# A change to a kernel

A Trainium2 kernel in Tile. Each change is traced through the code before it is run; then its result is given, and at the end why.

## The inputs

From the reference program:

~~~python
D_MODEL = 1024
BATCH = 1
SEQ = 128
DEPTH = 1
DEC_BATCH = 1
DEC_SEQ = 512
PAST_LEN = 256
GRID_W = 64
ML_HEADS = 4
ML_HEAD_DIM = D_MODEL // ML_HEADS
ML_WIDTH = ML_HEADS * ML_HEAD_DIM
DA_HEADS = 8
DA_HEAD_DIM = D_MODEL // (2 * DA_HEADS)
DA_V_DIM = 2 * DA_HEAD_DIM
DA_QK_WIDTH = 2 * DA_HEADS * DA_HEAD_DIM
DA_WIDTH = DA_HEADS * DA_V_DIM
D_FF = 2816
N_MOD = 9
N_GATE_COLS = 4 * ML_HEADS
CHUNK = 128
Q_BLOCK = 128
ROPE_BASE = 10000.0
EPS = 1e-6
IN_SIZES = (ML_WIDTH, ML_WIDTH, ML_WIDTH, ML_WIDTH, N_GATE_COLS,
            DA_QK_WIDTH, DA_QK_WIDTH, DA_WIDTH, D_MODEL, D_MODEL)
D_IN = 4 * ML_WIDTH + N_GATE_COLS + 2 * DA_QK_WIDTH + DA_WIDTH + 2 * D_MODEL
kernel_name = 'diffusion_hybrid_mlstm_diffattn_step'
~~~

The reference program's inputs, by name, type and shape:

~~~text
x_prompt: float32 [1, 128, 1024]
x_sample: float32 [1, 512, 1024]
c: float32 [1, 1024]
cache_k: float32 [1, 1, 256, 8, 2, 64]
cache_v: float32 [1, 1, 256, 8, 128]
state_C: float32 [1, 1, 2, 4, 256, 256]
state_n: float32 [1, 1, 2, 4, 256]
state_m: float32 [1, 1, 2, 4]
c_ctx: float32 [1024]
w_ada: float32 [1, 1024, 9216]
b_ada: float32 [1, 9216]
g_norm: float32 [1, 3, 1024]
ffn1_w1: float32 [1, 1024, 2816]
ffn1_w3: float32 [1, 1024, 2816]
ffn1_w2: float32 [1, 2816, 1024]
ffn2_w1: float32 [1, 1024, 2816]
ffn2_w3: float32 [1, 1024, 2816]
ffn2_w2: float32 [1, 2816, 1024]
w_in: float32 [1, 1024, 9232]
b_gate: float32 [1, 16]
g_qn: float32 [1, 64]
g_kn: float32 [1, 64]
lam_q1: float32 [1, 64]
lam_k1: float32 [1, 64]
lam_q2: float32 [1, 64]
lam_k2: float32 [1, 64]
g_sub: float32 [1, 128]
g_mh: float32 [1, 4, 256]
w_br_m: float32 [1, 1024, 1024]
w_br_d: float32 [1, 1024, 1024]
w_out: float32 [1, 1024, 1024]
~~~

## The kernel

This version passes the check below. Parts that the changes do not touch are left out, as marked.

~~~python
from contextlib import ExitStack, contextmanager
import concourse.bass as bass
import concourse.tile as tile
from concourse import mybir
from concourse._compat import with_exitstack
F32 = mybir.dt.float32
F32R = mybir.dt.float32r
BF16 = mybir.dt.bfloat16
AF = mybir.ActivationFunctionType
ALU = mybir.AluOpType
AX = mybir.AxisListType
PSUM = bass.MemoryType.PSUM
# ... lines 13 to 19 left out
KT = D // 128
# ... lines 21 to 26 left out
def tile_trunk(ctx: ExitStack, tc: tile.TileContext, a: dict):
# ... lines 28 to 68 left out
    rawp = ctx.enter_context(tc.tile_pool(name="raw", bufs=2))
    wp = ctx.enter_context(tc.tile_pool(name="wring", bufs=2))
# ... lines 71 to 73 left out
    def dma(out, in_):
        ins = nc.sync.dma_start(out=out, in_=in_)
        if in_order[0]:
            tc.keep_in_program_order(ins)
        return ins
    def load(pool, shape, src, **kw):
        t = pool.tile(shape, F32, **kw)
        dma(t, src)
        return t
    right = ExitStack()
    ntmp = right.enter_context(tc.tile_pool(name="ntmp", bufs=1, side="right"))
    def residual():
        stack = ExitStack()
        pool = stack.enter_context(tc.tile_pool(name="x1", bufs=1, side="right", reuse_waits="tile"))
# ... lines 88 to 108 left out
    def half(hf):
        return slice(hf * HALF, (hf + 1) * HALF)
    def load_raw(src):
        return load(rawp, [128, 2048], src, tag="raw", name="raw")
    def split_into(h, lo, src, raw=None):
        raw = load_raw(src) if raw is None else raw
# ... lines 115 to 117 left out
    def split_w(src, pool=None, tag="w", raw=None):
        p = pool or wp
        h = p.tile([128, 2048], F32R, tag=tag + "H", name="wH")
        lo = p.tile([128, 2048], F32R, tag=tag + "L", name="wL")
        return split_into(h, lo, src, raw)
    def mm3(ps, lh, ll, rh, rl, first, last):
        mm(ps, lh, rh, start=first, stop=False)
        mm(ps, lh, rl, start=False, stop=False)
        mm(ps, ll, rh, start=False, stop=last)
# ... lines 127 to 129 left out
        def tile(self, shape, dtype, tag, name):
            i = self.order.pop(0)
            self.order.append(i)
            return self.pool.tile(shape, dtype, tag=f"b{i}", name=name)
# ... lines 134 to 137 left out
    def rstd_of(pool, ss, inv_n, shape, tag, bufs=1, ytag=None, ybufs=1):
# ... lines 139 to 165 left out
            ps = psum.tile([128, 512], F32, tag="mm", name="ps_ss")
# ... lines 167 to 171 left out
            pool.tile([128, KT, T], F32R, tag="hH", name="hH"),
            pool.tile([128, KT, T], F32R, tag="hL", name="hL"),
# ... lines 174 to 190 left out
        return psum.tile([128, 512], F32, tag="mm", name="ps_f")[:, :HALF]
    class Granule:
        def __init__(self, nk, fetch):
            self.nk, self.fetch = nk, fetch
        def load(self):
            self.raw = rawp.tile([128, 2048], F32, tag="raw", name="raw")[:, : 512 * self.nk].rearrange("p (k n) -> p k n", n=256)
            self.loaded = self.fetch(self.raw)
            return self.loaded
        def two(self, pool, tag, n, bufs):
            return [pool.tile([128, n], F32R, tag=tag + c, name="w" + tag, bufs=bufs)[:, : n // 4 * self.nk] for c in "HL"]
        def parts(self, fp):
            nk, raw = self.nk, self.raw
            lo, hi = raw[:, :, 0:128], raw[:, :, 128:256]
# ... lines 204 to 245 left out
    class Winograd:
        begun = None
        def operand_sums(self, pair):
# ... lines 249 to 268 left out
            def low(i, r):
                kh, hf = places[i][0]
                ks = slice(2 * r, 2 * r + 2)
                next_of_vec(SS[i][:, 1, ks], a[r][kh][hf], SS[i][:, 0, ks].bitcast(F32), ALU.subtract)
# ... lines 273 to 277 left out
            def of(*todo):
# ... lines 279 to 290 left out
        def copy_of(self, p, tag, bufs=1, **kw):
# ... lines 292 to 434 left out
            def f(raw):
                n = b1 - b0
                for h in range(2):
                    ins = dma(raw[:, h * n : (h + 1) * n], self.w2[b0:b1, :, h, 256 * j : 256 * j + 256].rearrange("b p n -> p b n"))
                return ins.ins
# ... lines 440 to 630 left out
    class Columns:
        def __init__(self, n):
            self.todo, self.then, self.next, self.left = list(range(n)), {}, [], [8] * (n // 8)
        def place(self, n, csil, load, ahead=2):
            self.n, self.csil, self.load, self.ahead = n, csil, load, ahead
            self.fetch()
# ... lines 637 to 640 left out
        def tile(self, behind=None):
            self.n -= 1
            n, (raw, junk) = self.todo.pop(0), self.next.pop(0)
            ct = 16 + n
            with ExitStack() as st:
                if behind is not None:
                    st.enter_context(tc.issue_after(behind.ins))
                for v in range(2):
                    placed(vec.tensor_tensor_reduce(
                        out=junk, in0=raw, in1=self.csil[:, v, :], op0=ALU.mult, op1=ALU.add, scale=1.0, scalar=0.0,
                        accum_out=mod[:, ct, v : v + 1],
                    ))
            self.fetch()
            m = n // 8
            self.left[m] -= 1
            if self.left[m] == 0:
                j = slice(16 + 8 * m, 24 + 8 * m)
                tt(vec, mod[:, j, :], mod[:, j, :], b_ada[:, j, None].to_broadcast([128, 8, 2]), ALU.add)
                if m in self.then:
                    self.then[m]()
# ... lines 661 to 663 left out
    with ExitStack() as ph:
        fp = ph.enter_context(tc.tile_pool(name="ffn1", bufs=1))
        psum = Banks(ph.enter_context(tc.tile_pool(name="ps1", bufs=1, space=PSUM)))
# ... lines 667 to 674 left out
        class Opening:
# ... lines 676 to 678 left out
            def load(self, k):
                self.raw[k] = load(fp, [128, 2048], a["w_ada_k"][k], tag=("s1", "s2", "s4", "SO")[k % 4], name="raw_a")
            def bank(self, i, name):
                order, psum.order = psum.order, [i]
                t = psum.tile([128, 512], F32, tag="mm", name=name)
# ... lines 684 to 726 left out
                ps = psum.tile([128, 512], F32, tag="mm", name="ps_a")
# ... lines 728 to 740 left out
                ps = psum.tile([128, 512], F32, tag="mm", name="ps_at")
# ... lines 742 to 746 left out
            def norm(self, hf, d):
                c0 = hf * HALF
                h, lo = hs.hh(d, hf)
# ... lines 750 to 758 left out
        raws = [rawp.tile([128, 2048], F32, tag="raw", name="raw") for _ in range(2)]
# ... lines 760 to 771 left out
        def step(ps, k, hf, between=None):
            h, lo = hs.hh(k, hf)
# ... lines 774 to 790 left out
        psum.order = [4, 5, 6]
# ... lines 792 to 815 left out
        psum.order = [0, 1, 2, 3, 4, 5, 6, 7]
        first = acc()
        psum.order = [4, 5, 6]
# ... lines 819 to 857 left out
        psum.order = [4, 5, 6, 7, 0, 1, 2, 3]
# ... lines 859 to 876 left out
        def whole_units(w, gate, order):
            for f, hf in order:
                p = acc_tile(psum)
                for k in range(KT):
                    mm3(p, w.w(0, k, f), w.w(1, k, f), *hs.hh(k, hf), k == 0, k == KT - 1)
# ... lines 882 to 897 left out
        def load_columns(src):
            raw = ada_p[0].tile([128, D], F32, tag="raw", name="raw_a", bufs=2)
            nc.gpsimd.dma_start(out=raw, in_=src)
            return raw, ada_p[1]
        ada = ExitStack()
        ada_p = []
        def begin_columns():
            with tc.issue_after(hs.work[1][0].split_at):
                fourth()
            x_stack.close()
            pool = ada.enter_context(tc.tile_pool(name="ada", bufs=1, side="right", reuse_waits="tile"))
            csil = pool.tile([128, 2, D], F32, name="csil")
            dma(csil, a["c_rows"].partition_broadcast(128))
# ... lines 911 to 913 left out
            columns.place(11, csil, load_columns)
        box = {}
        places = []
        def add_pair(g):
            ps = slice(2 * g, 2 * g + 2)
# ... lines 919 to 922 left out
        def freed():
                t = hp.tile([128, 2, 2, 4, HALF], F32, tag="hL", name="ada").rearrange("p a b c n -> p (a b c n)")
                raws[:] = [t[:, :D], t[:, D : 2 * D]]
                junks[0] = t[:, 2 * D : 2 * D + D // 2].bitcast(BF16)
                columns.place(4, places[0], load_columns_down)
        def modulation(i, at):
            adds(i, at)
            if i < 20:
# ... lines 931 to 934 left out
                elif at and i == 18:
                    csil = fp.tile([128, 2, D], F32, tag="gB", name="csil")
                    places.append(csil)
                    dma(csil, csil_dram.partition_broadcast(128))
                    ada.close()
                    box["x"] = residual()
            elif at or 20 < i < 24 or i >= 28:
                if (i, at) == (20, 1):
# ... lines 943 to 946 left out
                    raws.insert(0, raws.pop())
                    junks[:] = [g[:, 2 * D :].bitcast(BF16)]
                    columns.place(9, places[0], load_columns_down, 4)
                for _ in range(TILES.get((i, at), 0)):
                    columns.tile(hs.at_vec)
        raws, junks = [], []
        def load_columns_down(src):
            raws.append(raws.pop(0))
            nc.gpsimd.dma_start(out=raws[0], in_=src)
# ... lines 956 to 960 left out
        def to_mixing(d, hf):
# ... lines 962 to 964 left out
            if d % 2:
                dma(x_dram[:, d - 1 : d + 1, half(hf)], box["x"][1][:, d - 1 : d + 1, half(hf)])
# ... lines 967 to 969 left out
        def norm2(psum, hf):
            rs = stats[hf].rstd(psum)
            xa, (hH, hL), shift = box["x"][1], hh2, m_of(3)
            for g in range(4):
                xs = xa[:, 2 * g : 2 * g + 2, half(hf)]
                tt(vec, xs, xs, rs[:, None, :].to_broadcast([128, 2, HALF]), ALU.mult)
                for d in (2 * g, 2 * g + 1):
                    for s0, s1, j in SEGS[hf]:
                        xd, sc, sh = xa[:, d, s0:s1], scale[:, 1, d, j : j + 1], shift[:, d, j : j + 1]
                        act(hH[:, d, s0:s1], xd, AF.Identity, scale=sc, bias=sh)
# ... lines 980 to 983 left out
                ins = tt(vec, hL[:, 2 * g : 2 * g + 2, half(hf)], xs, hH[:, 2 * g : 2 * g + 2, half(hf)].bitcast(F32), ALU.subtract)
# ... lines 985 to 991 left out
    hH, hL = hh2
    def tok_unit(psum, w, i, evac):
        wh, wl = w
        p = psum.tile([128, 512], F32, tag="mm", name="ps_t")
        p = p[:, :256]
        tok = slice(i * 128, (i + 1) * 128)
        for k in range(KT):
            mm3(p, hH[:, k, tok], hL[:, k, tok], wh[:, k * 256 : (k + 1) * 256], wl[:, k * 256 : (k + 1) * 256], k == 0, k == KT - 1)
        evac(p, i)
    def tok_group(psum, jobs, between):
        ps = [psum.tile([128, 512], F32, tag="mm", name="ps_t")[:, :256] for _ in jobs]
        for k in range(KT):
            for ((wh, wl), i, _), p in zip(jobs, ps):
                tok = slice(i * 128, (i + 1) * 128)
                mm3(p, hH[:, k, tok], hL[:, k, tok], wh[:, k * 256 : (k + 1) * 256], wl[:, k * 256 : (k + 1) * 256], k == 0, k == KT - 1)
            between(k)
        for (_, i, evac), p in zip(jobs, ps):
            evac(p, i)
    def feat_unit(psum, w, mt, hf, evac, z=None):
        cs = half(hf)
        p = psum.tile([128, 512], F32, tag="mm", name="ps_p")
# ... lines 1013 to 1015 left out
        evac(p, mt, hf)
    def feat_step(p, w, mt, cs, z, k):
        wh, wl = w
        zH, zL = z[k] if z else (hH[:, k], hL[:, k])
        col = k * 256 + mt * 128
        mm3(p, wh[:, col : col + 128], wl[:, col : col + 128], zH[:, cs], zL[:, cs], k == 0, k == KT - 1)
    class Fill:
        def __init__(self):
            self.q = []
# ... lines 1025 to 1037 stand in the diff
        def low(self):
            if self.lows:
                self.lows.pop(0)()
                return True
        def prefetch(self, i):
            self.high(i)
# ... lines 1044 to 1068 stand in the diff
            for _ in range(n):
                self.one()
        def pace(self, us, slots):
            self.due, self.rate = 0.0, us / slots
        def slot(self, least=1, weight=1.0):
            self.due += self.rate * weight
            while self.q and (least > 0 or self.due > 1.4):
                self.one()
                least -= 1
        def drain(self, keep=0):
            while len(self.q) > keep:
# ... lines 1080 to 1085 stand in the diff
        ]
    aT_dram = dp.tile([128, KT, T], F32, name="aT_dram")
    zT_dram = dp.tile([128, KT, T], F32, name="zT_dram")
    v_dram = dp.tile([4, 128, 5, 256], F32, name="v_dram")
    o_dram = dp.tile([128, KT, T], F32, name="o_dram")
    gm_dram = dp.tile([128, KT, T], F32, name="gm_dram")
# ... lines 1092 to 1097 left out
    mix = ctx.enter_context(ExitStack())
    gq_p = mix.enter_context(tc.tile_pool(name="mlgate", bufs=1))
    ident = load(gq_p, [128, 128], a["ident"], name="ident")
    identr = gq_p.tile([128, 128], F32R, name="identr")
    vec.tensor_copy(identr, ident)
    cols = gq_p.tile([128, 5, 4, 8], F32, name="cols")
# ... lines 1104 to 1111 stand in the diff
        wgH = wide_p.tile([128, KT, 128], F32R, tag="BH", name="wgH", bufs=2)
        wgL = wide_p.tile([128, KT, 128], F32R, tag="BL", name="wgL", bufs=2)
        act(wgH, raw, AF.Copy)
        tt(vec, wgL, raw, wgH.bitcast(F32), ALU.subtract)
        ps = ps_s.tile([128, 1536], F32, tag="sc", name="ps_g")
        def step(hf, k):
            cs = half(hf)
            mm3(ps[:, 512 * hf : 512 * hf + HALF], wgH[:, k, :], wgL[:, k, :], hH[:, k, cs], hL[:, k, cs], k == 0, k == KT - 1)
        return ps, step
    def gate_rows(gt, ps):
# ... lines 1122 to 1126 left out
        for hf in range(2):
            cs = half(hf)
# ... lines 1129 to 1151 left out
        for d0, fl in ((0, False), (32, True)):
            r = slice(d0, d0 + 4)
# ... lines 1154 to 1160 left out
        for t, srcs in ((Ml, M), (bl, b)):
            vec.tensor_copy(t[0:32], srcs[0:32, 127::128])
            vec.tensor_copy(t[32:64], srcs[32:64, 0::128])
# ... lines 1164 to 1196 left out
    def gate_cols():
        j, Q = Q_at[0]
        for i0, n in ((0, 4), (4, 1)):
            p = psum.tile([128, 4, 128], F32, tag="mm", name="ps_c")
            for i in range(n):
                tr(p[:, i, :], Q[:, (i0 + i) * 128 : (i0 + i + 1) * 128], ident)
            vec.tensor_copy(
                cols[:, i0 : i0 + n, 2 * j : 2 * j + 2, :].rearrange("p i q (d h) -> p i (q d) h", d=2),
# ... lines 1205 to 1213 stand in the diff
        sq = rope_place("q")
        act(sq, raw, AF.Square)
        ss = rope_p[0].tile([128, 20], F32, tag="ss", name="ss", bufs=2)
        vec.tensor_reduce(out=ss, in_=sq.rearrange("p t (g d) -> p (t g) d", d=64), axis=AX.X, op=ALU.add)
        rs = rstd_of(rope_p[0], ss, 1.0 / 64, [128, 20], "qk")
# ... lines 1219 to 1234 left out
    def project_q(pr, now=lambda f: f()):
        def make():
            q_tok[pr] = t = (ap if pr % 2 else qk).tile([128, 5, 256], F32, tag="qtok", name="q_tok")
            def evac(p, i):
                act(t[:, i, :], p, AF.Copy)
                if i == 4:
                    now(lambda: qk_norm_rope(t, tabs[0]))
            return evac
        return a["w_dq"][pr], make
    def project_k(pr, now=lambda f: f()):
        def make():
            t = (ap if pr % 2 else qk).tile([128, 5, 256], F32, tag="ktok", name="k_tok")
            k_tok[pr] = t
            def evac(p, i):
                act(t[:, i, :], p, AF.Copy)
                def whole():
                    qk_norm_rope(t, tabs[1])
                    nc.sync.dma_start(out=a["new_k"][:, pr * 256 : (pr + 1) * 256], in_=t[:, 4, :])
                if i == 4:
                    now(whole)
            return evac
        return a["w_dk"][pr], make
    def project_v(pr):
        def make():
            v_tok[pr] = t = ap.tile([128, 7, 256], F32, tag="vtok", name="v_tok", bufs=2)
            nc.sync.dma_start(out=t[:, 4:6, :], in_=a["cache_v"][:, :, pr * 256 : (pr + 1) * 256])
            def evac(p, i):
                act(t[:, i if i < 4 else 6, :], p, AF.Copy)
                if i == 4:
                    nc.sync.dma_start(out=a["new_v"][:, pr * 256 : (pr + 1) * 256], in_=t[:, 6, :])
            return evac
        return a["w_dv"][pr], make
    class Head:
        def __init__(self, hd):
            self.hd = hd
            self.pr, self.h = divmod(hd, 2)
# ... lines 1271 to 1274 left out
        def pack_queries(self):
            hs = slice(self.h * 128, (self.h + 1) * 128)
            qv = q_tok[self.pr][:, :, hs].rearrange("p t (c d) -> p t c d", c=2)
# ... lines 1278 to 1280 left out
        def pack_keys(self):
            hs = slice(self.h * 128, (self.h + 1) * 128)
            kv = self.kv = k_tok[self.pr][:, :, hs].rearrange("p t (c d) -> p t c d", c=2)
# ... lines 1284 to 1286 left out
        def turn_features(self, pk, dst, key, ev):
            for i0, n in ((0, 2), (2, 2), (4, 1)):
                p = psum.tile([128, 2, 2, 128], F32R, tag="mm", name="ps_qkT")
# ... lines 1290 to 1293 left out
                o = 768 if key and i0 == 4 else i0 * 128
                ev(dst[:, :, o : o + n * 128].rearrange("p c (i t) -> p c i t", i=n), p[:, :, :n, :].bitcast(F32))
        def queries(self):
# ... lines 1297 to 1304 left out
            ck = load(ap, [128, 2, 256], a["cache_kd"][:, self.hd], tag="asq", name="ck")
# ... lines 1306 to 1312 left out
        def scores(self, qi):
            s = ps_s.tile([128, 1536], F32, tag="sc", name="sc")
            qs = slice(qi * 128, (qi + 1) * 128)
            qT, kH, kL = self.qT, self.kH, self.kL
            for c in range(2):
                if qi < 4:
# ... lines 1319 to 1326 left out
            if qi < 4:
# ... lines 1328 to 1332 left out
            self.s[qi] = sv, 768 if qi < 4 else 128, mn, sm, rc
        def soft(self, qi):
            sv, w, mn, sm, rc = self.s[qi]
            p0 = ap.tile([128, 768], F32, tag="p0", name="p0", bufs=2)
            p1 = ap.tile([128, 768], F32, tag="p1", name="p1")
            for c, p in enumerate((p0, p1)):
                self.exp = act(p[:, :w], sv[:, c, :], AF.Exp, bias=mn[:, c : c + 1], scale=-1.0, accum_out=sm[:, c : c + 1])
            self.s[qi] = p0, p1, w, sm, rc
        def mix(self, qi):
            p0, p1, w, sm, rc = self.s[qi]
# ... lines 1343 to 1346 left out
            self.s[qi] = (p0, rc)
        def turn(self, qi):
            p0, rc = self.s[qi]
            nk = 6 if qi < 4 else 1
# ... lines 1351 to 1353 left out
                p = psum.tile([128, 4, 128], F32, tag="mm", name="ps_wT")
# ... lines 1355 to 1357 left out
            self.s[qi] = (wT, rc)
        def values(self, qi):
            wT, rc = self.s.pop(qi)
            nk = 6 if qi < 4 else 1
            p = psum.tile([128, 512], F32, tag="mm", name="ps_o")
            p = p[:, :128]
            for k in range(nk):
                kk = k if qi < 4 else 6
                mm(p, wT[:, k, :], v_tok[self.pr][:, kk, self.h * 128 : (self.h + 1) * 128], start=k == 0, stop=k == nk - 1)
            ts(self.ao[:, qi, :], p, rc[:, 0:1], ALU.mult)
# ... lines 1368 to 1375 left out
        def finish(self):
            aT = ap.tile([128, T], F32, tag="asq", name="aT")
            for i0, n in ((0, 4), (4, 1)):
                p = psum.tile([128, 4, 128], F32, tag="mm", name="ps_aT")
# ... lines 1380 to 1382 left out
            nc.sync.dma_start(out=aT_dram[:, self.hd, :], in_=aT)
    def gate_evac(dst, g, pool):
        def f(p, mt, hf):
            t = pool().tile([128, HALF], F32, tag="stage", name="stage", bufs=2)
            act(t, p, AF.Copy)
# ... lines 1388 to 1396 stand in the diff
    def pairs(tag, name):
        return [pair(tag, i, name) for i in range(4)]
    def load_columns_raw(src):
        t = rawp.tile([128, 2048], F32, tag="raw", name="raw_a")
        dma(t[:, :D], src)
        return t[:, :D], t[:, D : D + D // 2].bitcast(BF16)
    mqT, mkT = {}, {}
    def load_queries(h):
        mqT[h] = pair("q", h, "mqT")
        nc.sync.dma_start(out=mqT[h], in_=mq_dram[:, 2 * h : 2 * h + 2, :])
    def load_keys(h):
        mkT[h] = pair("k", h, "mkT")
        nc.sync.dma_start(out=mkT[h], in_=mk_dram[:, 2 * h : 2 * h + 2, :])
    def v_evac(h):
        def f(p, i):
            t = ap.tile([128, HALF], F32, tag="stage", name="stage", bufs=2)
            act(t[:, 0:256], p, AF.Copy)
            nc.sync.dma_start(out=v_dram[h][:, i, :], in_=t[:, 0:256])
        return f
    def feature(src, evac):
        fill.granule(src, lambda: feat_units(psum, evac()))
    def token(project):
        src, make = project
# ... lines 1420 to 1437 stand in the diff
        def __init__(self, kh, hf):
            self.k0, self.cs = 4 * kh, half(hf)
        def __getitem__(self, at):
            return (hH, hL)[at[1]][:, self.k0 + at[2], self.cs]
    class Gates(Winograd):
        at_sigmoid = None
        def __init__(self, fp, tmp, psum):
# ... lines 1445 to 1447 left out
            qk = [(a[n], dst, h, f) for h in range(4) for n, dst, f in (("w_mq", mq_dram, self.query), ("w_mk", mk_dram, self.plain))]
            o = [(a["w_mo"], o_dram, h, self.opening) for h in range(4)]
            self.work = []
            for src, dst, g, f in gate[:5] + qk[:3] + o[:1] + qk[3:5] + o[1:2] + qk[5:7] + o[2:3] + qk[7:] + o[3:] + gate[5:]:
                gr = Granule(4, lambda raw, src=src[g]: dma(raw, src))
                if f == self.query:
                    gr.scaled = dict(scale=0.0625)
                self.work.append([gr, lambda i: self.ops[i], self.done(dst, g, f), lambda i: None])
        def place_of_fourth(self):
            return self.fp.tile([128, 2, 4, HALF], F32R, tag="s6", name="S")
        def plain(self, t, p, u):
            if u is None:
# ... lines 1460 to 1462 left out
        def query(self, t, p, u):
            if u is None:
# ... lines 1465 to 1467 left out
        def opening(self, t, p, u):
            if self.at_sigmoid is None:
                with tc.issue_after(at_rope[0].ins):
                    tc.keep_in_program_order(nc.scalar.preload_act_table_set("sigmoid_and_others"))
            if u is not None:
# ... lines 1473 to 1475 left out
        def done(self, dst, g, out):
            def f(mt, hf, p, u):
                t = self.tmp.tile([128, HALF], F32, tag=("nsq", "nt")[mt], name="g_out", bufs=2)
                out(t, p, u)
                nc.sync.dma_start(out=dst[:, 2 * g + mt, half(hf)], in_=t)
            return f
    ropes, tabs, nlam, gs, rope_p = [], [], [None], [None], [None]
    wide = ExitStack()
    wide_p = wide.enter_context(tc.tile_pool(name="wide", bufs=1))
    G = Gates(wide_p, ntmp, psum)
    (src_q, e_q), (src_k, e_k) = project_q(0, ropes.append), project_k(0, ropes.append)
# ... lines 1487 to 1498 left out
    heads = [Head(hd) for hd in range(8)]
    gates = ExitStack()
    tok_group(psum, [(w_q, i, e_q) for i in (2, 3, 4)], lambda k: None)
# ... lines 1502 to 1506 left out
    x_stack.close()
    tok_group(psum, [(w_k, i, e_k) for i in (2, 3, 4)], lambda k: None)
# ... lines 1509 to 1512 left out
    def tables():
        tab0 = rope_p[0].tile([128, 4, 4, 64], F32, tag="pk", name="tab0", bufs=2)
        cosT, sinT, lamv = tab0[:, 0], tab0[:, 1], tab0[:, 2]
        g_q, g_k = (load(qk, [128, 64], a[n].partition_broadcast(128), name=n) for n in ("g_qn", "g_kn"))
# ... lines 1517 to 1520 left out
        gs[0] = load(qk, [128, 1], a["g_sub"], name="gs")
        ts(gs[0], gs[0], 1.0 - LAM_INIT, ALU.mult)
        ldot = qk.tile([128, 2], F32, name="ldot")
# ... lines 1524 to 1528 left out
        lexp = qk.tile([128, 2], F32, name="lexp")
        act(lexp, ldot, AF.Exp)
        nlam[0] = qk.tile([128, 1], F32, name="nlam")
        stt(nlam[0], lexp[:, 1:2], -LAM_INIT, lexp[:, 0:1], ALU.add, ALU.subtract)
        for nm, g in (("q", g_q), ("k", g_k)):
            A = qk.tile([128, 4, 64], F32, name="ropeA" + nm)
            B = qk.tile([128, 4, 64], F32, name="ropeB" + nm)
# ... lines 1536 to 1539 left out
            tabs.append((A, B, g))
    early = ExitStack()
    rope_p[0] = early.enter_context(tc.tile_pool(name="early", bufs=1, side="right", reuse_waits="tile"))
    def between(i, at):
# ... lines 1544 to 1546 left out
        elif (i, at) == (4, 1):
            early.close()
            pool = ada.enter_context(tc.tile_pool(name="adag", bufs=1, side="right", reuse_waits="tile"))
# ... lines 1550 to 1552 left out
            columns.place(len(IN_GATES), csil, load_columns)
        elif (i, at) == (len(G.work) - 2, 0):
            fill.q[0][3] = load_raw(fill.q[0][0])
        elif (i, at) == (len(G.work) - 1, 1):
            natural_log_exp()
            fill.prefetch(0)
        if (i, at) in IN_GATES:
            columns.tile(G.at_vec)
    IN_GATES = [(i, 1) for i in range(5, 17)]
    ada = ExitStack()
    G.products(G.work, between, narrow=2)
# ... lines 1564 to 1569 stand in the diff
    heads[0].pack()
    fill.units(3)
    heads[0].queries()
    fill.units(2)
    heads[0].keys(0)
    fill.units(2)
# ... lines 1576 to 1579 left out
    fill.units(2)
    fill.eager = False
    ROWS = {(0, 0): 1, (1, 0): 1, (1, 1): 1, (2, 0): 2}
    def aside(hd, qi, part):
        if hd == 0:
            for _ in range(ROWS.get((qi, part), 0)):
                next(rows, None)
        if part == 0:
            with written():
                fill.low()
        if part == 1 and hd == 1 and qi in (1, 2):
            gate_load(qi - 1)
        if part == 0 and hd == 1 and qi in (2, 3):
            gate_cols()
    one = (1, 0)
    UNITS = {hd: (one,) * 5 + ((1, 1, 1),) for hd in range(7)}
    UNITS[5] = UNITS[6] = (one,) * 5 + ((1, 1, 0),)
    UNITS[7] = (one,) * 4 + ((0, 0), (0, 0))
    late = None
    for hd in range(8):
        H = heads[hd]
        for qi in range(5):
            n = UNITS[hd][qi]
            with written():
                H.scores(qi)
                if qi > 0:
                    H.turn(qi - 1)
                H.soft(qi)
            aside(hd, qi, 0)
            fill.units(n[0])
            with written():
                H.mix(qi)
            if late is not None:
                late()
                late = None
            if qi > 0:
                with written():
                    H.values(qi - 1)
            if qi == 3 and hd < 7:
                with written():
                    heads[hd + 1].pack()
# ... lines 1621 to 1628 stand in the diff
        n = UNITS[hd][-1]
        with written():
            H.turn(4)
        if hd < 7:
            N = heads[hd + 1]
            N.queries()
            fill.units(n[0])
# ... lines 1636 to 1639 left out
            fill.units(n[1])
            N.keys(1)
            with written():
                fill.ahead()
            fill.units(n[2])
            late = H.finish
        else:
            fill.eager = True
            fill.units(1)
            H.values(4)
            H.finish_norm()
            fill.drain(2)
# ... lines 1652 to 1658 stand in the diff
    ada_p = ada.enter_context(tc.tile_pool(name="ada2", bufs=1, side="right"))
    mp = ml.enter_context(tc.tile_pool(name="ml", bufs=1, reuse_waits="tile"))
    psum = ml.enter_context(tc.tile_pool(name="ps3", bufs=8, space=PSUM, reuse_waits="tile"))
    mask = load(mp, [128, 2, 128], a["mask"], name="mask")
    fill.pace(0.6, 1)
    class Memory:
# ... lines 1665 to 1667 left out
        def load(self, fetch=nc.sync.dma_start):
            h = self.h
            self.P = mp.tile([128, 5, 2, 128], F32, tag="P", name="P", bufs=2)
            self.va = mp.tile([128, 5, 258], F32, tag="va", name="va", bufs=2)
            for d in range(2):
                fetch(
                    out=self.P[:, :, d, :], in_=nm_dram[32 * d + h].partition_broadcast(128).rearrange("p (c t) -> p c t", c=5)
                )
            fetch(out=self.va[:, :, 0:256], in_=v_dram[h])
            vec.memset(self.va[:, :, 256:257], 1.0)
            vec.memset(self.va[:, :, 257:258], 0.0)
            with ExitStack() as st:
              if h == 1:
                st.enter_context(tc.issue_after(mem[0].at_P.ins))
              for d in range(2):
                tt(vec, self.P[:, :, d, :], self.P[:, :, d, :], mask[:, d, None, :].to_broadcast([128, 5, 128]), ALU.add)
            self.ktok = mp.tile([128, 5, 256], F32, tag="ktok", name="mktok", bufs=2)
            self.hs = mp.tile([128, 5, 256], F32, tag="hs", name="hs", bufs=2)
        def load_c(self):
            self.C = [load(mp, [128, 2, 258], a["c_aug"][d, self.h], tag=f"C{d}", name="C", bufs=2) for d in range(2)]
        def prep(self, i):
            h = self.h
            q, k = mqT[h], mkT[h]
            tok = slice(i * 128, (i + 1) * 128)
            p = psum.tile([128, 512], F32, tag="mm", name="ps_k")
            for dt in range(2):
                tr(p[:, dt * 128 : (dt + 1) * 128], k[:, dt, tok], ident)
            act(self.ktok[:, i, :], p[:, 0:256], AF.Copy)
            p = psum.tile([128, 512], F32, tag="mm", name="ps_st")
            p = p[:, :128]
            for dt in range(2):
                mm(p, k[:, dt, tok], q[:, dt, tok], start=dt == 0, stop=dt == 1)
# ... lines 1700 to 1702 left out
        def cell(self, i, d, accumulate, inter, update):
            h = self.h
            hd = 4 * d + h
            va, hs, C = self.va, self.hs, self.C[d]
            p1 = psum.tile([128, 512], F32, tag="mm", name="ps_n1")
            p1 = p1[:, :258]
            mm(p1, self.P[:, i, d, :], va[:, i, :], start=True, stop=True)
            tok = slice(i * 128, (i + 1) * 128)
            num = p1
            if inter:
                p2 = psum.tile([128, 512], F32, tag="mm", name="ps_n2")
                p2 = p2[:, :258]
                for dt in range(2):
                    mm(p2, mqT[h][:, dt, tok], C[:, dt, :], start=dt == 0, stop=dt == 1)
                num = mp.tile([128, 258], F32, tag="num", name="num", bufs=3)
                self.nums.append(act(num, p2, AF.Copy, scale=cols[:, i, 2, hd : hd + 1]))
                tt(vec, num, p1, num, ALU.add)
            if update:
                wv_ = mp.tile([128, 258], F32, tag="wv", name="wv", bufs=2)
                act(wv_, va[:, i, :], AF.Copy, scale=cols[:, i, 1, hd : hd + 1])
# ... lines 1723 to 1727 left out
                    p3 = psum.tile([128, 512], F32, tag="mm", name="ps_u")
# ... lines 1729 to 1739 left out
            ts(den, num[:, 256:257], cols[:, i, 3, hd : hd + 1], ALU.max)
# ... lines 1741 to 1756 left out
        def finish(self, i):
            hs, so = self.hs, self.so
            stt(hs[:, i, :], hs[:, i, :], self.rs[:, i : i + 1], self.g, ALU.mult, ALU.mult)
            p = psum.tile([128, 512], F32, tag="mm", name="ps_hT")
            for dt in range(2):
                tr(p[:, dt * 128 : (dt + 1) * 128], hs[:, i, dt * 128 : (dt + 1) * 128], ident)
            tok = slice(i * 128, (i + 1) * 128)
            tt(vec, so[:, :, tok], p[:, 0:256].rearrange("p (a b) -> p a b", a=2), so[:, :, tok], ALU.mult)
            if self.h == 3:
                for dt in range(2):
                    z = zHL[6 + dt]
                    act(z[0][:, tok], so[:, dt, tok], AF.Copy)
                    tt(vec, z[1][:, tok], so[:, dt, tok], z[0][:, tok].bitcast(F32), ALU.subtract)
            elif i == 4:
                nc.sync.dma_start(out=zT_dram[:, 2 * self.h : 2 * self.h + 2, :], in_=so)
    def split_part(src, dst):
        act(dst[:, 0], src, AF.Copy)
        tt(vec, dst[:, 1], src, dst[:, 0].bitcast(F32), ALU.subtract)
        return dst[:, 0], dst[:, 1]
    aHL = []
    def attended():
        k = len(aHL)
        if k % 3 == 0:
            attended.raw = load(rawp, [128, min(3, KT - k), T], aT_dram[:, k : min(k + 3, KT), :], tag="raw", name="a_raw")
        if k < 4:
            t = in_pools["k"].tile([128, 2, T], F32R, tag=f"k{k}", name="aHL")
# ... lines 1783 to 1785 left out
        aHL.append(split_part(attended.raw[:, k % 3], t))
    mem = [Memory(h) for h in range(4)]
    in_order[0] = True
    mem[0].load(dma)
    mem[0].load_c()
    csil2 = ada_p.tile([128, 2, D], F32, name="csil")
# ... lines 1792 to 1797 stand in the diff
    for i in range(5):
        mem[0].prep(i)
        fill.slot(0, 0.5)
    for h in range(4):
        m = mem[h]
        later = [[] for _ in range(10)]
        if h < 3:
            mem[h + 1].load()
            for i in range(5):
                later[3 + i].append(lambda i=i: mem[h + 1].prep(i))
        if h > 0:
            for i in range(5):
                later[4 + i].append(lambda i=i: mem[h - 1].finish(i))
        if h == 3:
            for k in range(KT):
                later[2 + k].append(attended)
        later[9].append(m.gate)
        steps = [(s, 0, s >= 2, True, s < 3) if d == 0 else (3 - s, 1, s >= 2, True, s < 3) for s in range(4) for d in range(2)]
        steps += [(4, d, d == 1, False, True) for d in range(2)]
        for n, (st, then) in enumerate(zip(steps, later)):
# ... lines 1818 to 1822 left out
            fill.slot(0)
        m.stats()
    fill.drain()
# ... lines 1826 to 1829 left out
    def gate_of(src, g, mt, hf, **kw):
        if (mt, hf) == (0, 0):
            sig[0] = kw.pop("pool").tile([128, 2, T], F32, name="sig", **kw)
            nc.sync.dma_start(out=sig[0], in_=src[:, 2 * g : 2 * g + 2, :])
            act(sig[0], sig[0], AF.Sigmoid)
        return sig[0][:, mt, half(hf)]
    def d_evac(g):
        def f(p, mt, hf):
            t = gate_of(gd_dram, g, mt, hf, pool=mp, tag=("ktok", "P", "va", "hs")[g], bufs=2)
            ml_vec[0] = tt(vec, y1[g][:, mt, half(hf)], p, t, ALU.mult)
        return f
    ml_vec = [None]
    for g in range(4):
        fill.granule(a["w_brd"][g], feat_units(psum, d_evac(g), aHL))
    for i in range(5):
        with ExitStack() as st:
            if i == 0:
                st.enter_context(tc.issue_after(mem[3].nums[-2].ins))
            fill.one()
        mem[3].finish(i)
    for k in range(6):
        if k % 3 == 0:
            raw = load(rawp, [128, 3, T], zT_dram[:, k : k + 3, :], tag="raw", name="z_raw")
# ... lines 1853 to 1855 left out
    def load_columns_so(src):
        turn.append(turn.pop(0))
        t = mp.tile([128, 2, T], F32, tag=turn[0], name="raw_a", bufs=1 + (turn[0] == "ktok")).rearrange("p a t -> p (a t)")[:, :D]
        nc.gpsimd.dma_start(out=t, in_=src)
        return t, junk
    junk = mp.tile([128, 2, 258], F32, tag="N", name="junk", bufs=1).rearrange("p a n -> p (a n)")[:, : D // 2].bitcast(BF16)
    columns.place(5, csil2, load_columns_so, 2)
    for k in range(11):
        fill.one()
        if k % 2 == 0 and columns.n:
            columns.tile(ml_vec[0])
    ml.close()
    mix.close()
    psum = Banks(ctx.enter_context(tc.tile_pool(name="ps4", bufs=1, space=PSUM, reuse_waits="tile")))
    tmp = ctx.enter_context(tc.tile_pool(name="tmp", bufs=1))
    out = ExitStack()
    zp = out.enter_context(tc.tile_pool(name="yy", bufs=1))
    x_pairs = [pair("k", i, "x") for i in range(2)]
    with tc.tile_pool(name="gate", bufs=1, reuse_waits="tile") as gp:
        junk = gp.tile([128, D], BF16, name="junk")
        turn = [2, 3]
        def load_columns_pair(src):
            turn.append(turn.pop(0))
            raw = pair("k", turn[0], "raw_a").rearrange("p a t -> p (a t)")[:, :D]
            nc.gpsimd.dma_start(out=raw, in_=src)
            return raw, junk
        columns.place(7, csil2, load_columns_pair, 2)
        yH, yL = hh_tiles(zp)
        yHL = [(yH[:, k], yL[:, k]) for k in range(KT)]
        def m_evac(g):
            def f(p, mt, hf):
                cs = half(hf)
                t = gp.tile([128, HALF], F32, tag="ym", name="ym", bufs=3)
                tt(vec, t, p, gate_of(gm_dram, g, mt, hf, pool=gp, tag="sig", bufs=2), ALU.mult)
                ml_vec[0] = tt(vec, t, t, y1[g][:, mt, cs], ALU.add)
                d = 2 * g + mt
                act(yH[:, d, cs], t, AF.Copy)
                tt(vec, yL[:, d, cs], t, yH[:, d, cs].bitcast(F32), ALU.subtract)
            return f
        for g in range(4):
            fill.granule(a["w_brm"][g], feat_units(psum, m_evac(g), zHL))
        for g in range(2):
            nc.sync.dma_start(out=x_pairs[g], in_=x_dram[:, 2 * g : 2 * g + 2, :])
        fill.units(2)
        while fill.q:
            fill.units(2)
            if columns.n:
                columns.tile(ml_vec[0])
                if not columns.n:
                    x_pairs += [pair("k", i, "x") for i in range(2, 4)]
                    for g in range(2, 4):
                        nc.sync.dma_start(out=x_pairs[g], in_=x_dram[:, 2 * g : 2 * g + 2, :])
    ada.close()
    x = [x_pairs[d // 2][:, d % 2, :] for d in range(KT)]
    fp = out.enter_context(tc.tile_pool(name="out", bufs=1))
    class Halves:
        def __init__(self, lo, hi):
            self.t = (lo, hi)
# ... lines 1914 to 1918 left out
    W.append(split_w(a["w_out"][2], fp, "w2"))
    raw = load_raw(a["w_out"][3])
    t = [in_pools["q"].tile([128, 1024], F32R, tag=f"q{i}", name="wo") for i in range(4)]
# ... lines 1922 to 1925 left out
    W.append((Halves(t[0], t[1]), Halves(t[2], t[3])))
# ... lines 1927 to 1930 left out
    def out_units(hf):
        def evac(p, mt, hf):
            d = 2 * g + mt
            add_residual(x, p, d, hf, m5)
            nc.sync.dma_start(out=x2_dram[:, d, half(hf)], in_=x[d][:, half(hf)])
            st[hf].add(d)
        for g in range(4):
            for mt in range(2):
                feat_unit(psum, W[g], mt, hf, evac, yHL)
# ... lines 1940 to 1965 left out
    hs.fp = ctx.enter_context(tc.tile_pool(name="ffn2", bufs=1, reuse_waits="tile"))
# ... lines 1967 to 1988 left out
        raw = pair("k", 2, "raw_a").rearrange("p a t -> p (a t)")[:, :D]
# ... lines 1990 to 2017 left out
def lay_out(inputs):
# ... lines 2019 to 2047 left out
    at = 0
# ... lines 2049 to 2085 left out
    tok = np.arange(512)
# ... lines 2087 to 2125 left out
~~~

## The check

Each version is built for the chip and then run in the instruction-level simulator with its race detector on. The run must end, and the outputs must be finite and agree with the reference within bounds. A version can fail by a data race, a semaphore race, a deadlock, NaN or inf, wrong values, a read of memory that it has not written, or a refusal by the build. The simulator fills memory that was never written with NaN and refuses most reads of bytes that still belong to an earlier tile. Tile gives a tile its slot at its first write; tiles of one tag take their slots in the order in which the code first writes them, while other ready work may be reordered; a deadlock over slots is found when the kernel is built. The race detector takes semaphore waits and drains, with what follows from them, as order. Queue order serves between TensorE's matmuls and transposes, except in the row-tile case below; on another engine it does not order a compute instruction's write after an earlier compute instruction's read, whatever the distance. It also counts as data races, when nothing orders them, two engines on one PSUM bank and 32-partition quadrant, reads included; two matmuls from different row tiles of one tiling mode into one bank and quadrant; and two Pool instructions in which different Q7 cores both read or both write the same 16 partitions, the cores being counted from each operand's start partition. A wait on an engine's compute instruction covers its earlier compute instructions. Most reads of SBUF or PSUM bytes last written under another tensor's name are refused, padding included.

## Change 1, to the kernel above

~~~diff
--- before.py
+++ after.py
@@ -1025,13 +1025,37 @@
             self.due = self.rate = 0.0
             self.eager = True
             self.lows = []
+            self.spare, self.live = None, []
         def granule(self, src, units):
             self.q.append([src, units, None, None])
+        def pair(self, srcs, units):
+            for half in range(2):
+                self.q.append([(srcs, half), units if half else None, None, None])
+        def load(self, src):
+            if not isinstance(src, tuple):
+                return load_raw(src)
+            raw = rawp.tile([128, 2048], F32, tag="raw", name="raw")
+            srcs, h = src
+            for g in range(2):
+                dma(raw.rearrange("p (k n) -> p k n", n=512)[:, :, 256 * g : 256 * g + 256], srcs[g][:, 4 * h : 4 * h + 4, :])
+            return raw
+        def place(self, i):
+            if self.spare is not None and "x" not in self.live and i + 2 < len(self.q):
+                key, pool = "x", self.spare
+            elif self.live.count("w") < 2:
+                key, pool = "w", wp
+            else:
+                return None
+            self.live.append(key)
+            return [pool.tile([128, 2048], F32R, tag=key + t, name="w" + t) for t in "HL"]
         def high(self, i):
             if i < len(self.q) and self.q[i][2] is None:
                 g = self.q[i]
-                raw = load_raw(g[0]) if g[3] is None else g[3]
-                g[2] = h, lo = [wp.tile([128, 2048], F32R, tag="w" + t, name="w" + t) for t in "HL"]
+                t = self.place(i)
+                if t is None:
+                    return
+                raw = self.load(g[0]) if g[3] is None else g[3]
+                g[2] = h, lo = t
                 act(h, raw, AF.Copy)
                 self.lows.append(lambda: tt(vec, lo, raw, h.bitcast(F32), ALU.subtract))
                 return True
@@ -1044,25 +1068,36 @@
             while i == 0 and self.low():
                 pass
         def ahead(self):
-            for i in range(2):
+            for i in range(4):
                 if self.high(i):
                     break
-            if len(self.q) > 2 and self.q[2][3] is None:
-                self.q[2][3] = load_raw(self.q[2][0])
+            if sum(g[2] is None and g[3] is not None for g in self.q) < 2:
+                for g in self.q[:6]:
+                    if g[2] is None and g[3] is None:
+                        g[3] = self.load(g[0])
+                        break
         def one(self):
             if not self.q:
                 return
-            g = self.q[0]
+            first = self.q[0]
+            wide = first[1] is None
+            g = self.q[1] if wide else first
+            if callable(g[1]):
+                g[1] = g[1]()
             self.prefetch(0)
+            if wide and len(g[1]) % 2:
+                self.high(1)
+                while self.low():
+                    pass
             if self.eager:
                 self.prefetch(1)
                 self.low()
-            if callable(g[1]):
-                g[1] = g[1]()
             cost, f = g[1].pop(0)
-            f(g[2])
+            f((first[2], g[2]) if wide else g[2])
+            if wide and len(g[1]) <= 1 or not g[1]:
+                self.live.pop(0)
             if not g[1]:
-                self.q.pop(0)
+                del self.q[: 1 + wide]
             self.due -= cost
             return cost
         def units(self, n):
@@ -1080,6 +1115,21 @@
                 self.one()
     def tok_units(psum, evac):
         return [(2.6, lambda w, i=i: tok_unit(psum, w, i, evac)) for i in range(5)]
+    def wide_units(psum, evacs):
+        at = [None]
+        def half_unit(ws, i, h):
+            if h == 0:
+                at[0] = wide_ps[0].tile([128, 512], F32, tag="wide", name="ps_t")
+            p = at[0]
+            tok = slice(i * 128, (i + 1) * 128)
+            wh, wl = ws[h]
+            for k in range(4):
+                c, kk = slice(512 * k, 512 * k + 512), 4 * h + k
+                mm3(p, hH[:, kk, tok], hL[:, kk, tok], wh[:, c], wl[:, c], kk == 0, kk == KT - 1)
+            if h:
+                for j, evac in enumerate(evacs):
+                    evac(p[:, 256 * j : 256 * j + 256], i)
+        return [(2.8, lambda ws, i=i, h=h: half_unit(ws, i, h)) for i in range(5) for h in range(2)]
     def feat_units(psum, evac, z=None):
         return [
             (3.3, lambda w, mt=mt, hf=hf: feat_unit(psum, w, mt, hf, evac, z)) for mt in range(2) for hf in range(2)
@@ -1104,8 +1154,9 @@
     decay = gq_p.tile([128, 64, 5], F32, name="decay")
     att = ExitStack()
     qk = att.enter_context(tc.tile_pool(name="qk", bufs=1))
-    psum = att.enter_context(tc.tile_pool(name="ps2", bufs=5, space=PSUM))
     ps_s = att.enter_context(tc.tile_pool(name="ps2s", bufs=1, space=PSUM))
+    banks, wide_ps = ExitStack(), []
+    psum = banks.enter_context(tc.tile_pool(name="ps2", bufs=5, space=PSUM))
     fill = Fill()
     def gate_products():
         raw = load(rawp, [128, KT, 128], a["w_g"], tag="raw", name="wg_raw")
@@ -1205,9 +1256,9 @@
                 p[:, :n].rearrange("p i (b c) -> p i b c", c=32)[:, :, :, 0:4],
             )
     def rope_place(of):
-        if not in_pools:
+        if not late_p:
             return rope_p[0].tile([128, 5, 256], F32, tag="pk", name="rope", bufs=2)
-        return pair("k", "qk".index(of), "rope").rearrange("p a b -> p (a b)").rearrange("p (t n) -> p t n", t=5)
+        return late_p[0].tile([128, 5, 256], F32, tag="rope", name="rope")
     at_rope = [None]
     def qk_norm_rope(raw, tab):
         A, B, g = tab
@@ -1388,9 +1439,11 @@
             nc.sync.dma_start(out=dst[:, 2 * g + mt, half(hf)], in_=t)
         return f
     in_pools = {}
+    late_p = []
     def begin_pools():
         gates.close()
-        in_pools["k"] = ctx.enter_context(tc.tile_pool(name="mlk", bufs=1, side="right"))
+        late_p.append(att.enter_context(tc.tile_pool(name="late", bufs=1, reuse_waits="tile")))
+        fill.spare = late_p[0]
     queries_of = ExitStack()
     def pair(tag, i, name):
         return in_pools[tag].tile([128, 2, T], F32, tag=f"{tag}{i}", name=name)
@@ -1420,18 +1473,24 @@
         fill.granule(src, lambda: tok_units(psum, make()))
     def values_of(h):
         token((a["w_mv"][h], lambda: v_evac(h)))
+    def wide(*projects):
+        fill.pair([src for src, _ in projects], lambda: wide_units(psum, [make() for _, make in projects]))
     def projections(pr):
-        token(project_k(pr))
-        token(project_q(pr))
+        wide(project_k(pr), project_q(pr))
+    def memory_values(h):
+        return a["w_mv"][h], lambda: v_evac(h)
     def gate_unit(src, dst, g, pool):
         feature(src[g], lambda: gate_evac(dst, g, pool))
     attention, memory = (lambda: ap), (lambda: mp)
     token(project_v(0))
-    for pr in range(1, 4):
-        projections(pr)
-        token(project_v(pr))
-    for h in range(4):
-        values_of(h)
+    projections(1)
+    token(project_v(1))
+    projections(2)
+    token(project_v(2))
+    projections(3)
+    wide(project_v(3), memory_values(0))
+    wide(memory_values(1), memory_values(2))
+    values_of(3)
     gate_unit(a["w_gm"], gm_dram, 3, memory)
     gate_unit(a["w_gd"], gd_dram, 3, memory)
     class Of:
@@ -1564,6 +1623,9 @@
     wide.close()
     ada.close()
     right.close()
+    banks.close()
+    psum = att.enter_context(tc.tile_pool(name="ps2m", bufs=4, space=PSUM, reuse_waits="tile"))
+    wide_ps.append(att.enter_context(tc.tile_pool(name="ps2w", bufs=1, space=PSUM, reuse_waits="tile")))
     ap = att.enter_context(tc.tile_pool(name="att", bufs=1, reuse_waits="tile"))
     rope_p[0] = ap
     gt = gates.enter_context(tc.tile_pool(name="gates", bufs=1))
@@ -1621,8 +1683,6 @@
             aside(hd, qi, 1)
             if (hd, qi) == (0, 2):
                 begin_pools()
-            elif hd == 6 and qi < 4:
-                load_keys(qi)
             fill.units(n[1])
             with written():
                 fill.ahead()
@@ -1652,7 +1712,10 @@
             with written():
                 H.finish()
     att.close()
+    fill.spare = None
+    in_pools["k"] = ctx.enter_context(tc.tile_pool(name="mlk", bufs=1, side="right", reuse_waits="tile"))
     in_pools["q"] = queries_of.enter_context(tc.tile_pool(name="mlq", bufs=1, side="right", reuse_waits="tile"))
+    load_keys(0)
     load_queries(0)
     ml = ExitStack()
     ada = ExitStack()
@@ -1792,6 +1855,7 @@
     dma(csil2, csil_dram.partition_broadcast(128))
     in_order[0] = False
     for h in range(1, 4):
+        load_keys(h)
         load_queries(h)
     with written():
         fill.units(3)
~~~

### Trace

**Step 1. Hunks in order.**
- `Fill.__init__`: adds `spare` and `live`.
- `pair`, `load`, `place`: queue entries for half weights; a tuple source fills one `raw` tile from two sources; weights go to `x` (late pool, one slot) or `w` (wp, two slots).
- `high`, `ahead`, `one`: placement may fail, look-ahead is deeper, and `live` is popped.
- `wide_units`: a [128, 512] fp32 PSUM tile of tag `wide`, in two halves of four k steps.
- PSUM pools: `ps_s` is opened before `ps2`; `ps2` moves to its own stack `banks`.
- `rope_place`: after `begin_pools`, one tag `rope` with one slot replaces pairs k0 and k1.
- `begin_pools`: opens `late` in place of `mlk`.
- Queue: pairs (k,q) for pr 1 to 3, (v3, mv0), (mv1, mv2).
- `banks.close()`, then `ps2m` with four banks and `ps2w` with one.
- Key loads move from head 6 to after `att.close()`, where `mlk` now opens.

**Step 2. Do queue indices and `live` agree?**
A pair makes two entries, the first with units `None`, so `wide = first[1] is None` and `g = self.q[1]`. The list has 10 units ordered (0,0),(0,1),...,(4,1). At the first trip its length is 10, even, so only `first[2]` is needed; `ws[0]` is used and `ws[1]` may be None. At the second trip the length is 9: `self.high(1)` and the flush of `lows` precede the half that reads `ws[1]`.

After the ninth unit the length is 1, so `live.pop(0)` drops the first half, whose last read was that unit. After the tenth, the second pop and `del self.q[:2]`. A narrow entry pops once. `place` tries entries in queue order and, where it fails for i, it also fails for i+1, because the `x` condition only tightens. So `live` is in queue order. If entry 0 is unplaced, `live` is empty and placement works; if only entry 1 is unplaced, `live` holds one key, so a `w` is free. No `None` weight reaches a matmul that reads it.

**Step 3. Can an `x` tile outlive `late`?**
`x` needs `i + 2 < len(self.q)`, so the last two entries (gm, gd) never take it. `fill.drain(2)` runs before `att.close()`, so every `x` entry has been consumed.

**Step 4. Are q, k and v made in time for the heads?**
Units: v0 5, pair1 10 (15), v1 20, pair2 30, v2 35, pair3 45, v3 with mv0 55, mv1 with mv2 65, mv3 70. The old queue also had 70. The printed preamble issues 9; heads 0 to 4 issue 8 each, heads 5 and 6 seven.
- Pack for head 2 (head 1, qi 3) comes after about 21; 15 are needed.
- Pack for head 4 (head 3, qi 3): 37 against 30.
- Pack for head 6 (head 5, qi 3): 53 against 45.
- `values(0)` of head 6: about 58 against 55 for v3.

Each margin is positive. For the reused slots, k3 is first written at unit 36, in head 3, after head 3 was packed in head 2. v3 starts at unit 46, in head 4, when v1 belongs to finished head 3.

**Step 5. Is the wide matmul legal?**
`wh[:, c]` is 512 columns and the output 512 fp32, exactly one 2 KiB bank; the Trainium skill's PSUM page gives that as the limit. `start` is at kk 0 and `stop` at kk 7, so the half at h=1 continues without a second start. Another group opening between the halves would clear bits only in its own bank, and `wide` is a bank of its own. Both evacuations are ScalarE reads for k, q, v and memory values; the next tile of tag `wide` waits for them.

**Step 6. PSUM count and closing order.**
`ps_s` is 1536 fp32, 3 banks; with `ps2` 5 that is 8, and after `banks.close()` 3 + 4 + 1 = 8. `ps2` is the topmost PSUM pool when closed. `G` keeps the old pool, but `G.products` comes earlier. Other closures read `psum` late, so they see `ps2m`, and `wide_ps[0]` is filled before the first wide unit.

**Step 7. The split load.**
`raw` viewed as "p (k n)" with n=512 is [128, 4, 512]; each write covers [128, 4, 256] from `srcs[g][:, 4 * h : 4 * h + 4, :]`. Columns 0:256 and 256:512 of every k are written, so all 2048 are. This needs three-dimensional sources. `lay_out` is left out. `w_gm[3]` is loaded into a 2-D `raw`, and Granule loads blocks into a 3-D view, so the DMA tolerates one flattened side; the rank itself is not shown. A small risk stays.

**Step 8. Do the raw slots (two) deadlock?**
After 9 units, with eager prefetch, `live` is [w, w] for pair1. Head 0 qi 0: no place, v1's raw is loaded. qi 1: p2a's raw. qi 2: `begin_pools` sets `spare`, so v1 goes to `x`; its low part is queued. One raw is pending, so `ahead` loads p2b: a third raw, whose slot is v1's. That DMA waits for v1's `tt`, issued by `fill.low()` at qi 3.

Does that `tt` depend on the waiting DMA? It reads `raw` and `h` of v1, which exist. Between them come scores, turn and soft of head 0, none of which shows a read fed by a later sync DMA. The wait is therefore satisfied if ordering acts per engine. `written()` is left out; if it ordered across engines the DMA would hang, but the printed lines do not show that.

**Step 9. One rope slot.**
`sq` is written by Square and read by the reduce. A second rope tile is in left-out lines; a cycle needs one that is written while `sq` is still to be read. Nothing printed reads `sq` later. In a wide unit the k and q norms follow one another, so first writes stay in order.

**Step 10. Space and moved keys.**
`late` is 16384 + 5120 = 21504 bytes where `mlk` took 20480: growth of 1 KiB; the total cannot be formed. `late` sits above `ap` after `gates.close()`, and closes with `att`.
`load_keys(0)` comes after `mlk` opens and before `mem[0].prep`; keys 1 to 3 are loaded before the loop that preps them. `pair("k", ...)` is no longer called by rope, because `rope_place` now takes its tile from `rope_p` or `late_p`.

**Step 11. Weighing.**
No printed line closes a failure. The open points are, in order, a slot deadlock through the third raw tile or the single rope slot, then a build refusal over source rank or space. The riskiest new access is the raw load in `ahead` behind a pending low part; `fill.low()` in `aside`, which needs nothing from it, closes it. The forecast is a pass.

Verdict before the run: it passes the check (chance of passing: 70 in 100).

### Result

The version passed the check. It also gave the right result on a Trainium2 chip.

## Why change 1 passed

A near version deadlocked:

~~~text
DeadlockException: Deadlock detected!
Tile wH_10882 (needed by I-10884, InstActivation from kernel.py::44) is waiting for a slot of tag 'wH' (without tag= or offset=, a tile's tag is its name) of pool 'wring' (bufs=2); all of that tag's slots are held by wH_10384, wH_10820.
Tile a_raw_12523 (needed by I-12524, InstDMACopy from kernel.py::75) is waiting for a slot of tag 'raw' of pool 'raw' (bufs=2); all of that tag's slots are held by a_raw_12408, raw_10387.
Tile aHL_12410 (needed by I-12411, InstActivation from kernel.py::44) is waiting for a slot of tag 'k0' of pool 'mlk' (bufs=1); all of that tag's slots are held by mkT_11185.
[cut]
~~~

From that version to this one (the hunks that bear on the fault; 3 others are left out):

~~~diff
--- before.py
+++ after.py
@@ -1026,5 +1026,5 @@
             self.eager = True
             self.lows = []
-            self.spare, self.since = None, 0
+            self.spare, self.live = None, []
         def granule(self, src, units):
             self.q.append([src, units, None, None])
@@ -1041,14 +1041,20 @@
             return raw
         def place(self, i):
-            self.since += 1
-            if self.spare is not None and self.since > 2 and i + 2 < len(self.q):
-                self.since = 0
-                return [self.spare.tile([128, 2048], F32R, tag="x" + t, name="w" + t) for t in "HL"]
-            return [wp.tile([128, 2048], F32R, tag="w" + t, name="w" + t) for t in "HL"]
+            if self.spare is not None and "x" not in self.live and i + 2 < len(self.q):
+                key, pool = "x", self.spare
+            elif self.live.count("w") < 2:
+                key, pool = "w", wp
+            else:
+                return None
+            self.live.append(key)
+            return [pool.tile([128, 2048], F32R, tag=key + t, name="w" + t) for t in "HL"]
         def high(self, i):
             if i < len(self.q) and self.q[i][2] is None:
                 g = self.q[i]
+                t = self.place(i)
+                if t is None:
+                    return
                 raw = self.load(g[0]) if g[3] is None else g[3]
-                g[2] = h, lo = self.place(i)
+                g[2] = h, lo = t
                 act(h, raw, AF.Copy)
                 self.lows.append(lambda: tt(vec, lo, raw, h.bitcast(F32), ALU.subtract))
@@ -1063,10 +1069,9 @@
                 pass
         def ahead(self):
-            n = 2 + (self.spare is not None) + (len(self.q) > 1 and self.q[0][1] is None and callable(self.q[1][1]) is False and len(self.q[1][1]) == 1)
-            for i in range(n):
+            for i in range(4):
                 if self.high(i):
                     break
             if sum(g[2] is None and g[3] is not None for g in self.q) < 2:
-                for g in self.q[: n + 2]:
+                for g in self.q[:6]:
                     if g[2] is None and g[3] is None:
                         g[3] = self.load(g[0])
@@ -1090,4 +1095,6 @@
             cost, f = g[1].pop(0)
             f((first[2], g[2]) if wide else g[2])
+            if wide and len(g[1]) <= 1 or not g[1]:
+                self.live.pop(0)
             if not g[1]:
                 del self.q[: 1 + wide]
~~~

The riskiest place is the claim on a `wring` slot. Weights are split ahead of use, and a `wH` tile takes its slot at its first write, `act(h, raw, AF.Copy)`, which is issued among the attention work. Where it does not take the spare pool, `place` now returns `None` unless `self.live.count("w") < 2`. `high` then leaves before any load or activation, and `live.pop(0)` gives the key back only after the last unit that reads it has been issued. So no third `w` set is begun while two are unread.

The near version chose by a counter, `self.since > 2`, and otherwise took `wp` without asking whether a slot was free. `i + 2 < len(self.q)` also sends the last entries to `wp`. Its message shows the result: `wH_10882`, needed by an activation, waits while `wH_10384` and `wH_10820` hold both slots of `wring`. Likely that activation stands ahead of ScalarE evacuations which the units reading the held weights need; the message is cut and does not name them. The waits on `raw` and on `k0` of `mlk` look like consequences.

The deciding rule is `bufs=2`, in the code and the message, with a slot taken at first write, as the check states. Three hunks of that diff are left out; no run isolates them.

The trace in hindsight. Step 2 decided it: a key is counted in and popped after the last reading unit. It did not follow what an activation issued without a free slot would block, and step 11 ranked the raw load in `ahead` as riskiest, not the `wring` claim.

One false count, in step 4: "k3 is first written at unit 36". Unit 36 is the h=0 half, which evacuates nothing; the first write is at unit 37, still in head 3, so the margin stands.

Step 8 (`written()`), step 9 (second rope tile), step 7 (source rank) and step 10 (total space) rested on left-out lines. The pass settles those as build and simulator doubts; the right result on the chip is separate evidence.

To carry over. When a change splits weights ahead of use into a tag with few slots, check that each early first write is issued only if a slot's last reader has already been issued, including at the queue's end where a spare pool is refused.
